# A change to a kernel

A Trainium2 kernel in Tile for eight cores. Each change is traced through the code before it is run; then its result is given, and at the end why.

## The inputs

From the reference program:

~~~python
D_MODEL = 1024
BATCH = 1
SEQ = 256
DEPTH = 2
MIX_WIDTH = D_MODEL
POOL_WIDTH = MIX_WIDTH // 2
POOL_WINDOWS = (2, 4, 8, 16)
N_POOL_GROUPS = len(POOL_WINDOWS)
POOL_GROUP = POOL_WIDTH // N_POOL_GROUPS
ATTN_WIDTH = MIX_WIDTH - POOL_WIDTH
HEAD_DIM = 64
N_HEADS = ATTN_WIDTH // HEAD_DIM
N_KV_HEADS = 2
GQA_GROUP = N_HEADS // N_KV_HEADS
WINDOW = 128
BLOCK = 128
Q_OFF = POOL_WIDTH
K_OFF = Q_OFF + N_HEADS * HEAD_DIM
V_OFF = K_OFF + N_KV_HEADS * HEAD_DIM
IN_WIDTH = V_OFF + N_KV_HEADS * HEAD_DIM
N_KEYS = 128
N_EXPERTS = N_KEYS * N_KEYS
PEER_HEADS = 8
PEER_TOPK = 16
D_KEY = 256
D_HALF = D_KEY // 2
PEER_CHUNK = 128
RMS_EPS = 1e-6
N_MOD = 6
kernel_name = "hybrid_pool_swa_peer_adaln_trunk"
_drawn_inputs = setup_float32
def setup_float32(seed: int = 0) -> dict:
    key = jax.random.key(0)
    ks = jax.random.split(key, 20)
    f32 = jnp.float32
    nrm = lambda k, shape, s: jax.random.normal(k, shape, f32) * s
    return {
        "x": nrm(ks[0], (BATCH, SEQ, D_MODEL), 1.0),
        "c": nrm(ks[1], (BATCH, D_MODEL), 1.0),
        "w_ada": nrm(ks[2], (DEPTH, D_MODEL, N_MOD * D_MODEL), 0.5 * D_MODEL ** -0.5),
        "b_ada": nrm(ks[3], (DEPTH, N_MOD * D_MODEL), 0.02),
        "norm1_g": 1.0 + nrm(ks[4], (DEPTH, D_MODEL), 0.05),
        "norm2_g": 1.0 + nrm(ks[5], (DEPTH, D_MODEL), 0.05),
        "w_in": nrm(ks[6], (DEPTH, D_MODEL, IN_WIDTH), D_MODEL ** -0.5),
        "pool_w": nrm(ks[7], (DEPTH, N_POOL_GROUPS, POOL_GROUP, POOL_GROUP), POOL_GROUP ** -0.5),
        "pool_scale": 1.0 + nrm(ks[8], (DEPTH, POOL_WIDTH), 0.1),
        "q_norm_g": 1.0 + nrm(ks[9], (DEPTH, HEAD_DIM), 0.05),
        "k_norm_g": 1.0 + nrm(ks[10], (DEPTH, HEAD_DIM), 0.05),
        "attn_sinks": nrm(ks[11], (DEPTH, N_HEADS), 0.5),
        "mix_norm_g": 1.0 + nrm(ks[12], (DEPTH, MIX_WIDTH), 0.05),
        "w_out": nrm(ks[13], (DEPTH, MIX_WIDTH, D_MODEL), MIX_WIDTH ** -0.5),
        "peer_wq": nrm(ks[14], (DEPTH, D_MODEL, PEER_HEADS * D_KEY), D_MODEL ** -0.5),
        "peer_subkeys": nrm(ks[15], (DEPTH, 2, N_KEYS, D_HALF), D_HALF ** -0.5),
        "peer_u": nrm(ks[16], (DEPTH, N_EXPERTS, D_MODEL), D_MODEL ** -0.5),
        "peer_v": nrm(ks[17], (DEPTH, N_EXPERTS, D_MODEL), PEER_HEADS ** -0.5),
    }
def setup_float32(seed=0):
    import zlib
    import numpy as np
    out = dict(_drawn_inputs(seed))
    spreads = {}
    factors = {'norm2_g': 3.08, 'q_norm_g': 5.081, 'k_norm_g': 5.027, 'attn_sinks': 8.0}
    for name, (base, spread) in spreads.items():
        noise = np.random.default_rng([zlib.crc32(name.encode()), seed]).standard_normal(out[name].shape)
        drawn = base * np.exp(spread * noise) if base else spread * noise
        out[name] = __import__('jax').numpy.asarray(drawn.astype(out[name].dtype))
    for name, factor in factors.items():
        out[name] = (out[name] * factor).astype(out[name].dtype)
    return out
def setup_inputs():
    return {k: jnp.asarray(v).astype(jnp.bfloat16) for k, v in setup_float32(0).items()}
~~~

## The kernel

This version passes the check below. Parts that the changes do not touch are left out, as marked.

~~~python
import numpy as np
from concourse import mybir
import concourse.bass as bass
AF = mybir.ActivationFunctionType
ALU = mybir.AluOpType
AX = mybir.AxisListType
BF = mybir.dt.bfloat16
F32 = mybir.dt.float32
F16 = mybir.dt.float16
U32 = mybir.dt.uint32
GROUP = [list(range(8))]
EPS = 1e-6
CORES = ("core_a", "core_b", "hbm")
WINDOWS = (2, 4, 8, 16)
NT = 16
def input_shard_spec():
    return {
        "w_ada": (None, None, CORES),
        "b_ada": (None, CORES),
        "peer_u": (None, CORES, None),
        "peer_v": (None, CORES, None),
    }
def bf16_np(a):
    import ml_dtypes
# ... lines 25 to 39 stand in the diff
        for hh in range(2):
            for q in range(128):
                h, t = q // NT, 128 * hh + NT * r + q % NT
                dist = t - key
# ... lines 44 to 59 stand in the diff
        nxt = []
        for g, n in live:
            done = False
            for _ in range(n):
                try:
                    next(g)
                except StopIteration:
                    done = True
                    break
            if not done:
                nxt.append((g, n))
        live = nxt
# ... lines 72 to 89 stand in the diff
        tc.psum_pool(name="psO", bufs=2) as psO,
    ):
# ... lines 92 to 143 stand in the diff
                big(w_in[l][:, i, :], ins["w_in"][l, 128 * i:128 * i + 128])
        def load_wout(l):
            pw[l] = wp.tile([128, 4, 128], BF, name="pw")
            big(pw[l][:], ins["pool_w"][l].rearrange("g c d -> c g d"))
            w_out[l] = wp.tile([128, 8, 1024], BF, name="w_out")
            for i in range(4):
                big(w_out[l][:, i, :], ins["w_out"][l, 128 * i:128 * i + 128])
            for g in range(2):
                for i in range(2):
                    big(w_out[l][g * 64:(g + 1) * 64, 4 + 2 * i:6 + 2 * i, :],
                        ins["w_out"][l, 512 + g * 256 + 128 * i:640 + g * 256 + 128 * i].rearrange("(h d) n -> d h n", d=64))
        def load_wq(l):
            subk[l] = wp.tile([128, 2, 128], BF, name="subk")
            big(subk[l][:], ins["peer_subkeys"][l].rearrange("p n d -> n p d"))
            wq[l] = wp.tile([128, 8, 2048], BF, name="wq")
            for i in range(8):
                for j in range(2):
                    big(wq[l][:, i, 1024 * j:1024 * j + 1024], ins["peer_wq"][l, 128 * i:128 * i + 128, 1024 * j:1024 * j + 1024])
        def load_v(l):
# ... lines 163 to 205 stand in the diff
        mixg = lambda l: sm[:, 40 + 8 * l:48 + 8 * l]
        psc = lambda l: sm[:, 56 + 4 * l:60 + 4 * l]
        qkg = cp.tile([128, 2], F32, name="qkg")
# ... lines 209 to 219 stand in the diff
                n = cc.remote_dma_broadcast_einops(dst_ap, src_ap, remote_sem=recv, **kw)
                cc.wait_inc(recv, n, acquire=[dst])
        GATHER = dict(repeat="R p f -> S p R f")
        A2A = dict(rearrange="R p S f -> S p R f")
        mod = {}
        def do_mod(l):
            pm = psG.tile([128, 512], F32, name="pg")
            for m in range(6):
                for k in range(8):
                    T_.matmul(pm[:, m:m + 1], wada[l][:, k, m * 128:(m + 1) * 128], cond[:, k:k + 1],
                              start=(k == 0), stop=(k == 7))
            mown = cp.tile([128, 6], F32, name=f"mown{l}")
            V_.tensor_add(mown[:], pm[:, 0:6], sm[:, 64 + 6 * l:70 + 6 * l])
            md = cp.tile([128, 8, 6], F32, name=f"mod{l}")
            exchange(md[:], md[:], mown[:], "mod", **GATHER)
            mf = md[:].rearrange("p r f -> p (r f)")
            A1 = cp.tile([128, 8], F32, name=f"A1_{l}")
            A2 = cp.tile([128, 8], F32, name=f"A2_{l}")
            V_.scalar_tensor_tensor(A1[:], mf[:, 8:16], 1.0, n1g(l), op0=ALU.add, op1=ALU.mult)
            V_.scalar_tensor_tensor(A2[:], mf[:, 32:40], 1.0, n2g(l), op0=ALU.add, op1=ALU.mult)
            mod[l] = dict(B1=mf[:, 0:8], A1=A1[:], g1=mf[:, 16:24], B2=mf[:, 24:32], A2=A2[:], g2=mf[:, 40:48])
            yield
        def bc(ap, n):
            return ap.unsqueeze(2).broadcast_to([128, ap.shape[1], n])
        H = [dict(), dict()]
        for hh in range(2):
            s = H[hh]
            s["qz"] = cp.tile([128, 2, 4, NT], F16, name=f"qz{hh}")
            s["sqz"] = cp.tile([128, 2, 4, NT], BF, name=f"sqz{hh}")
            P_.memset(s["qz"][:], 0.0)
            P_.memset(s["sqz"][:], 0.0)
        def new_hz(hh):
# ... lines 252 to 257 stand in the diff
        for k in range(2):
            S_.activation(xn[:, k, :], xall[:, k, :], AF.Square, accum_out=ssq[:, k:k + 1])
        rsqrt(rx[:], ssq[:], 1.0 / 1024, "x")
        for k in range(2):
            V_.tensor_scalar_mul(xn[:, k, :], xall[:, k, :], rx[:, k:k + 1])
        pt = psT.tile([128, 1024], BF, name="pt")
        for c in range(8):
            T_.transpose(pt[:, 32 * c:32 * c + 32], xown[:, 128 * c:128 * c + 128], ident[0:32, 0:32])
        for hh in range(2):
            xT = sp.tile([128, 8, NT], F32, name=f"xT{hh}")
            V_.tensor_copy(xT[:], pt[:, 0:256].rearrange("p (c h t) -> p c h t", h=2, t=NT)[:, :, hh, :])
            H[hh]["x"] = xT
        sinkr = cp.tile([128, 2], F32, name="sinkr")
        scs = {}
        for hh in range(2):
            scs[hh] = cp.tile([128, 257], F32, name=f"sc{hh}")
        def sinks_prep():
            pg = psG.tile([128, 512], F32, name="pg")
            T_.matmul(pg[:, 0:16], ones[0:1, :], sinks[:], start=True, stop=True)
            sinkp = cp.tile([128, 2, 8], F32, name="sinkp")
            V_.tensor_mul(sinkp[:], pg[:, 0:16].rearrange("p (a h) -> p a h", h=8),
                          hm[:, 0:8].unsqueeze(1).broadcast_to([128, 2, 8]))
            V_.reduce_sum(sinkr[:], sinkp[:], axis=AX.X)
        def h_first(hh):
            hz = new_hz(hh)
            pt = psT.tile([128, 1024], F16, name="pt")
            for c in range(8):
                T_.transpose(pt[:, 128 * c:128 * c + 128], xn[:, hh, c * 128:(c + 1) * 128], id16)
            for c in range(8):
                src = pt[:, 128 * c:128 * c + 128].rearrange("p (r t) -> p r t", t=NT)
                if c % 2 == 0:
                    V_.tensor_scalar(hz[:, 1:9, c, :], src, mod[0]["A1"][:, c:c + 1], mod[0]["B1"][:, c:c + 1],
                                     op0=ALU.mult, op1=ALU.add)
                else:
                    S_.activation(hz[:, 1:9, c, :], src, AF.Identity, bias=mod[0]["B1"][:, c:c + 1],
                                  scale=mod[0]["A1"][:, c:c + 1])
            yield
# ... lines 295 to 301 stand in the diff
            xa = sp.tile([128, 8, NT], F32, name=f"xa{hh}")
            V_.tensor_mul(xa[:], xt, bc(A, NT))
            r = sp.tile([128, NT], F32, name=f"rstd{hh}")
            rsqrt(r[:], p[:, 0:NT], 1.0 / 1024, hh)
            yield
            V_.tensor_mul(xa[:], xa[:], r[:].unsqueeze(1).broadcast_to([128, 8, NT]))
# ... lines 308 to 310 left out
        def M(l, hh):
            s, W = H[hh], w_in[l]
            hz = s["hz"]
            if hh == 0:
                P_.memset(hz[:, 0], 0.0)
                edge = sp.tile([128, 8, NT], F16, name="edge")
                V_.tensor_copy(edge[:], hz[:, 8])
                s["edge"] = edge
            else:
# ... lines 320 to 326 stand in the diff
            S_.activation(sqk[:], pk_[:, 0:128], AF.Square)
            yield
            for g in range(2):
                for hg in range(4):
                    o = 512 + 256 * g + 64 * hg
                    for c in range(8):
                        T_.matmul(pk_[64 * g:64 * g + 64, 256 + NT * hg:256 + NT * hg + NT], W[:, c, o:o + 64], hw[:, c, 1, :],
                                  start=(c == 0), stop=(c == 7))
                ss = slice(64 * g, 64 * g + 64)
                qsrc = pk_[ss, 256:320].rearrange("p (h t) -> p h t", h=4)
# ... lines 337 to 343 stand in the diff
            rsqrt(rr[:], pss[:, 0:3], 1.0 / 64, hh)
            for c in range(8):
                T_.matmul(pk_[:, 128:256], W[:, c, 1152:1280], hz[:, 1:9, c, :], start=(c == 0), stop=(c == 7))
            for g in range(4):
                for c in range(8):
                    T_.matmul(pk_[:, 320 + 32 * g:352 + 32 * g], W[:, c, 128 * g:128 * g + 128],
                              hw[:, c].rearrange("p s t -> p (s t)"), start=(c == 0), stop=(c == 7))
            yield
            rkb = sp.tile([128, 2, 64], F16, name=f"rkb{hh}")
            V_.tensor_copy(rkb[:], rr[:, 0:2].unsqueeze(2).broadcast_to([128, 2, 64]))
            kraw = sp.tile([128, 128], F16, name=f"kraw{hh}")
            S_.copy(kraw[:], pk_[:, 0:128])
            vT = sp.tile([128, 128], F16, name=f"vT{hh}")
            S_.copy(vT[:], pk_[:, 128:256])
            pT = sp.tile([128, 4, 32], F32, name="pT")
            S_.copy(pT[:].rearrange("p g t -> p (g t)"), pk_[:, 320:448])
            T_.matmul(pss[:, 128:256], rkb[:].rearrange("p g d -> p (g d)"), id16, start=True, stop=True)
            KT[hh] = sp.tile([128, 128], F16, name=f"KT{hh}")
            V_.tensor_mul(KT[hh][:], kraw[:], pss[:, 128:256])
            yield
            nk = 128 * (hh + 1)
            for kh in range(hh + 1):
                T_.matmul(pss[:, 256 + 128 * kh:384 + 128 * kh], s["qz"][:].rearrange("p g h t -> p (g h t)"), KT[kh][:],
                          start=True, stop=True)
            pt = psT.tile([128, 1024], F16, name="pt")
            T_.transpose(pt[:, 0:128], vT[:], id16)
            VT[hh] = sp.tile([128, 128], F16, name=f"VT{hh}")
            S_.copy(VT[hh][:], pt[:, 0:128])
            sc = scs[hh]
            V_.tensor_copy(sc[:, nk:nk + 1], sinkr[:, l:l + 1])
            V_.scalar_tensor_tensor(sc[:, 0:nk], pss[:, 256:256 + nk], rr[:, 2:3], bias[:, 128 * hh:128 * hh + nk],
                                    op0=ALU.mult, op1=ALU.add)
            nmx = sp.tile([128, 1], F32, name=f"nmx{hh}")
            V_.tensor_reduce(nmx[:], sc[:, 0:nk + 1], axis=AX.X, op=ALU.max, negate=True)
            yield
            pr = sp.tile([128, 257], F16, name=f"pr{hh}")
            den = sp.tile([128, 1], F32, name=f"den{hh}")
            S_.activation(pr[:, 0:nk + 1], sc[:, 0:nk + 1], AF.Exp, bias=nmx[:], accum_out=den[:])
            a2 = sp.tile([128, 4, 32], F32, name="a2")
            a4 = sp.tile([128, 4, 32], F32, name="a4")
            P_.tensor_add(a2[:, :, 1:32], pT[:, :, 1:32], pT[:, :, 0:31])
            P_.tensor_add(a4[:, 1:4, 3:32], a2[:, 1:4, 3:32], a2[:, 1:4, 1:30])
            P_.tensor_add(a2[:, 2:4, 7:32], a4[:, 2:4, 7:32], a4[:, 2:4, 3:28])
            P_.tensor_add(a4[:, 3, 16:32], a2[:, 3, 16:32], a2[:, 3, 8:24])
            P_.tensor_copy(a4[:, 0:3:2, 16:32], a2[:, 0:3:2, 16:32])
            P_.tensor_mul(a4[:, :, 16:32], a4[:, :, 16:32], inv[:, hh])
            pooled = sp.tile([128, 4, NT], F16, name=f"pooled{hh}")
            P_.tensor_sub(pooled[:], a4[:, :, 16:32], pT[:, :, 16:32])
            yield
            V_.reciprocal(den[:], den[:])
            V_.tensor_scalar_mul(pr[:, 0:nk], pr[:, 0:nk], den[:])
            pt = psT.tile([128, 1024], F16, name="pt")
            for kh in range(hh + 1):
                T_.transpose(pt[:, 128 * kh:128 * kh + 128], pr[:, 128 * kh:128 * kh + 128], id16)
            prT = sp.tile([128, 256], F16, name=f"prT{hh}")
# ... lines 399 to 405 stand in the diff
            for kh in range(hh + 1):
                T_.matmul(po[:, 0:128], VT[kh][:], prT[:, 128 * kh:128 * kh + 128], start=(kh == 0), stop=(kh == hh))
            for g in range(2):
                ss = slice(g * 64, g * 64 + 64)
                V_.tensor_copy(y[ss, 4:8, :], po[ss, g * 64:(g + 1) * 64].rearrange("p (h t) -> p h t", h=4))
            yield
            ysq = sp.tile([128, 8, NT], BF, name=f"ysq{hh}")
            S_.activation(ysq[:], y[:], AF.Square)
            for hf in range(2):
                for c in range(4):
                    T_.matmul(po[:, 256 + NT * hf:256 + NT * hf + NT], ones, ysq[:, 4 * hf + c, :], start=(c == 0), stop=(c == 3))
            V_.tensor_mul(y[:], y[:], bc(mixg(l), NT))
            yield
            ry = sp.tile([128, 2 * NT], F32, name=f"ry{hh}")
            rsqrt(ry[:], po[:, 256:256 + 2 * NT], 1.0 / 512, hh)
            yn = sp.tile([128, 8, NT], F16, name=f"yn{hh}")
# ... lines 422 to 428 stand in the diff
                              start=(k == 0), stop=(k == 7))
            x1 = sp.tile([128, 8, NT], F32, name=f"x1{hh}")
            V_.tensor_mul(x1[:], pm[:, 0:8 * NT].rearrange("p (c t) -> p c t", c=8), bc(mod[l]["g1"], NT))
            V_.tensor_add(x1[:], x1[:], s["x"][:])
            s["x1"] = x1
            yield
            h2 = sp.tile([128, 8, NT], F16, name=f"h2{hh}")
            yield from norm_mod(x1[:], mod[l]["A2"], mod[l]["B2"], h2[:], hh)
            s["h2"] = h2
            h2a = sp.tile([128, 8, 8, NT], F16, name=f"h2a{hh}", tag=f"hx{hh}")
            exchange(h2a[:], h2a[:].rearrange("p r c t -> p r (c t)"), h2[:].rearrange("p c t -> p (c t)"), f"q{hh}", **GATHER)
            s["h2a"] = h2a
        def subkeys(l):
            pt = psT.tile([128, 1024], BF, name="pt")
            for p in range(2):
                T_.transpose(pt[:, 128 * p:128 * p + 128], subk[l][:, p, :], ident)
            subT = sp.tile([128, 256], BF, name="subT")
            S_.copy(subT[:], pt[:, 0:256])
            subk[l] = subT
# ... lines 448 to 454 stand in the diff
                              start=(c == 0), stop=(c == 7))
                if j % 4 == 3:
                    yield
            qb = sp.tile([128, 2, 8, NT], F16, name=f"qb{hh}")
            S_.copy(qb[:].rearrange("p q h t -> p h q t"), pq[:, 0:256].rearrange("p (h q t) -> p h q t", q=2, t=NT))
            pS = psG.tile([128, 512], F32, name="pg")
            for p in range(2):
                T_.matmul(pS[:, 128 * p:128 * p + 128], qb[:, p].rearrange("p h t -> p (h t)"), subk[l][:, 128 * p:128 * p + 128],
                          start=True, stop=True)
            sS = sp.tile([128, 256], F32, name=f"sS{hh}")
            V_.tensor_copy(sS[:], pS[:, 0:256])
            s["sS"] = sS
            yield
        def R(l, hh):
# ... lines 469 to 473 left out
            for p in range(2):
                src, rep = sS[:, 128 * p:128 * p + 128], s2[:, 128 * p:128 * p + 128]
                V_.max(tv[:, p, 0:8], src)
                V_.max_index(ti[:, p, 0:8], tv[:, p, 0:8], src)
                yield
                V_.match_replace(rep, tv[:, p, 0:8], src, -1e30)
# ... lines 480 to 482 left out
            tif = sp.tile([128, 2, 16], F16, name="tif")
            S_.copy(tif[:], ti[:])
            cand = sp.tile([128, 256], F32, name="cand", tag="cand")
            V_.tensor_add(cand[:].rearrange("p (i j) -> p i j", i=16),
                          tv[:, 0, :].unsqueeze(2).broadcast_to([128, 16, 16]),
                          tv[:, 1, :].unsqueeze(1).broadcast_to([128, 16, 16]))
            yield
            bv = sp.tile([128, 16], F32, name="bv")
            bj = sp.tile([128, 16], U32, name="bj")
            c2 = sp.tile([128, 256], F32, name="c2", tag="s2")
            V_.max(bv[:, 0:8], cand[:])
            V_.match_replace(c2[:], bv[:, 0:8], cand[:], -1e30)
            yield
# ... lines 496 to 504 stand in the diff
            yield
            ku = sp.tile([128, 2, 16], U32, name="ku")
            V_.tensor_single_scalar(ku[:, 0, :], bj[:], 4, op=ALU.logical_shift_right)
            V_.tensor_single_scalar(ku[:, 1, :], bj[:], 15, op=ALU.bitwise_and)
            kf = sp.tile([128, 2, 16], F16, name="kf")
            V_.tensor_copy(kf[:], ku[:])
            yield
            L = sp.tile([128, 2, 16, 16], F16, name="L", tag="cand")
            for p in range(2):
                V_.tensor_tensor(L[:, p], kf[:, p, :].unsqueeze(1).broadcast_to([128, 16, 16]), iotaI, op=ALU.is_equal)
# ... lines 515 to 520 stand in the diff
            pkm = sp.tile([128, 3, 2, 16], F32, name="pkm")
            V_.tensor_mul(pkm[:], pk[:].unsqueeze(2).broadcast_to([128, 3, 2, 16]),
                          hm[:, 8:10].unsqueeze(1).unsqueeze(3).broadcast_to([128, 3, 2, 16]))
            pkt = sp.tile([128, 3, 2, 16], F32, name="pkt")
            V_.transpose(pkt[:].rearrange("p a x k -> p (a x k)"), pkm[:].rearrange("p a x k -> p (a x k)"))
            pkT = sp.tile([128, 3, NT], F16, name=f"pkT{hh}")
            V_.tensor_add(pkT[:], pkt[:, :, 0, :], pkt[:, :, 1, :])
# ... lines 528 to 535 stand in the diff
                V_.tensor_tensor(oh1[:], iotaB, tb(0), op=ALU.is_equal)
                yield
                V_.tensor_mul(oh1[:], oh1[:], tb(2))
                for bb in range(2):
                    pG = psO.tile([128, 512], F32, name="po")
                    for q in range(4):
                        t = 4 * bb + q
                        T_.matmul(pG[:, 128 * q:128 * q + 128], oh2[:, :, t], oh1[:, :, t], start=True, stop=True)
                    t0 = 8 * b + 4 * bb
                    S_.copy(Gs[:, :, t0:t0 + 4], pG[:].rearrange("p (q n) -> p n q", q=4))
                yield
            Gr = sp.tile([128, 8, 16, NT], F16, name=f"Gr{hh}")
# ... lines 548 to 551 left out
        def A(l, hh):
            s = H[hh]
            ge = sp.tile([128, 16, 128], F16, name=f"ge{hh}", tag=f"ge{hh}")
            for jj in range(4):
# ... lines 556 to 562 stand in the diff
            s["ge"] = ge
            yield
        def O(l, hh):
            s = H[hh]
            ge = s["ge"]
            for i in range(4):
                gv = ge[:, 4 * i:4 * i + 4, :].rearrange("p j (r t) -> p j r t", t=NT)
                V_.tensor_mul(gv, gv, s["Gr"][:, :, 4 * i:4 * i + 4, :].rearrange("p r j t -> p j r t"))
            oS = sp.tile([128, 8, 8, NT], F16, name="oS", tag="Gs")
            for cq in range(2):
                po = psO.tile([128, 512], F32, name="po")
                for q in range(4):
                    c = 4 * cq + q
                    for j in range(16):
                        T_.matmul(po[:, 128 * q:128 * q + 128], vw[l][:, j, 128 * c:128 * c + 128], ge[:, j, :],
                                  start=(j == 0), stop=(j == 15))
                    if q < 3:
                        yield
                dst = oS[:, :, 4 * cq:4 * cq + 4, :].rearrange("p s c t -> p c s t")
                src = po[:].rearrange("p (c s t) -> p c s t", c=4, t=NT)
                if cq == 0:
                    S_.copy(dst, src)
                else:
                    V_.tensor_copy(dst, src)
                yield
            oR = sp.tile([128, 8, 8, NT], F16, name=f"oR{hh}", tag=f"hx{hh}")
            exchange(oR[:], oR[:].rearrange("p r c t -> p r (c t)"), oS[:].rearrange("p s c t -> p s (c t)"), f"o{hh}", **A2A)
            s["oR"] = oR
            yield
        def N(l, hh):
            s = H[hh]
            oR = s["oR"]
            pf = psO.tile([128, 512], F32, name="po")
            for r in range(8):
                T_.matmul(pf[:, 0:128], id16, oR[:, r].rearrange("p c t -> p (c t)"), start=(r == 0), stop=(r == 7))
            x2 = sp.tile([128, 8, NT], F32, name=f"x2{hh}")
            V_.tensor_mul(x2[:], pf[:, 0:128].rearrange("p (c t) -> p c t", c=8), bc(mod[l]["g2"], NT))
            V_.tensor_add(x2[:], x2[:], s["x1"][:])
            s["x"] = x2
            yield
            if l == 0:
                hn = sp.tile([128, 8, NT], F16, name=f"hn{hh}")
                yield from norm_mod(x2[:], mod[1]["A1"], mod[1]["B1"], hn[:], hh)
                hz = new_hz(hh)
                exchange(hz[:, 1:9], hz[:, 1:9].rearrange("p r c t -> p r (c t)"), hn[:].rearrange("p c t -> p (c t)"),
                         f"h{hh}", **GATHER)
            else:
                xb = sp.tile([128, 8, NT], BF, name=f"xb{hh}")
                V_.tensor_copy(xb[:], x2[:])
                pt = psT.tile([128, 1024], BF, name="pt")
                for c in range(8):
                    T_.transpose(pt[0:NT, 128 * c:128 * c + 128], xb[:, c, :], ident)
                xo = sp.tile([NT, 1024], BF, name="xo", tag=f"xo{hh}")
                V_.tensor_copy(xo[:], pt[0:NT, :])
                s["xo"] = xo
                fin = wp.tile([NT, 8, 1024], BF, name=f"fin{hh}", tag=("w_in", "w_out")[hh])
# ... lines 619 to 649 stand in the diff
~~~

## The check

Each version is built for the chip and then run in the instruction-level simulator with its race detector on. The run must end, and the outputs must be finite and agree with the reference within bounds. A version can fail by a data race, a semaphore race, a deadlock, NaN or inf, wrong values, a read of memory that it has not written, or a refusal by the build. The simulator fills memory that was never written with NaN and refuses most reads of bytes that still belong to an earlier tile. Tile gives a tile its slot at its first write; tiles of one tag take their slots in the order in which the code first writes them, while other ready work may be reordered; a deadlock over slots is found when the kernel is built.

## Change 1, to the kernel above

~~~diff
--- before.py
+++ after.py
@@ -25,15 +25,15 @@
     return np.ascontiguousarray(a).astype(ml_dtypes.bfloat16)
 def tables():
     p = np.arange(128)
-    cst = np.zeros((128, 258), np.float32)
-    cst[:, 0:128] = np.eye(128)
-    cst[:, 128:256] = 1.0
-    cst[:, 256:258] = p[:, None] // 64 == np.arange(2)[None, :]
-    c16 = np.zeros((128, 128 + 256 + 1024), np.float32)
-    c16[:, 0:128] = np.eye(128)
-    c16[:, 128:384] = np.repeat(np.arange(16), 16)[None, :]
-    c16[:, 384:] = np.repeat(np.arange(128), 8)[None, :]
-    bias = np.zeros((8, 128, 384), np.float32)
+    a = np.zeros((128, 258), np.float32)
+    a[:, 0:128] = np.eye(128)
+    a[:, 128:256] = 1.0
+    a[:, 256:258] = p[:, None] // 64 == np.arange(2)[None, :]
+    b = np.zeros((8, 128, 1930), np.float32)
+    b[:, :, 0:256] = np.repeat(np.arange(16), 16)
+    b[:, :, 256:1280] = np.repeat(np.arange(128), 8)
+    b[:, :, 1664:1672] = p[:, None] // NT == np.arange(8)[None, :]
+    b[:, :, 1672:1674] = (p[:, None] // NT) % 2 == np.arange(2)[None, :]
     inv = np.zeros((8, 2, 4, NT), np.float32)
     key = np.arange(256)
     for r in range(8):
@@ -44,16 +44,16 @@
                 ok = (dist >= 0) & (dist < 128)
                 row = np.where(ok, -(2.0 ** -(h + 1)) * dist, -1e30)
                 if hh == 0:
-                    bias[r, q, 0:128] = row[0:128]
+                    b[r, q, 1280:1408] = row[0:128]
                 else:
-                    bias[r, q, 128:384] = row
+                    b[r, q, 1408:1664] = row
             for g, w in enumerate(WINDOWS):
                 for t in range(NT):
                     inv[r, hh, g, t] = 1.0 / min(128 * hh + NT * r + t + 1, w)
-    hm = np.zeros((128, 10), np.float32)
-    hm[:, 0:8] = p[:, None] // NT == np.arange(8)[None, :]
-    hm[:, 8:10] = (p[:, None] // NT) % 2 == np.arange(2)[None, :]
-    return cst, c16, bias.reshape(8 * 128, 384), inv.reshape(8, 128), hm
+    hi = bf16_np(inv).astype(np.float32)
+    b[:, :, 1674:1802] = hi.reshape(8, 1, 128)
+    b[:, :, 1802:1930] = (inv - hi).reshape(8, 1, 128)
+    return bf16_np(a), bf16_np(b.reshape(8 * 128, 1930))
 def run(*gens):
     live = [g if isinstance(g, tuple) else (g, 1) for g in gens]
     while live:
@@ -72,18 +72,14 @@
 def kernel(tc, ins, outs):
     nc = tc.nc
     out = outs[0]
-    cst_np, c16_np, bias_np, inv_np, hm_np = tables()
-    cst_d = nc.inline_tensor(bf16_np(cst_np), name="cst_tab")
-    c16_d = nc.inline_tensor(c16_np.astype(np.float16), name="c16_tab")
-    bias_d = nc.inline_tensor(bf16_np(bias_np), name="bias_tab")
-    inv_d = nc.inline_tensor(inv_np, name="inv_tab")
-    hm_d = nc.inline_tensor(hm_np, name="hm_tab")
+    a_np, b_np = tables()
+    a_d = nc.inline_tensor(a_np, name="a_tab")
+    b_d = nc.inline_tensor(b_np, name="b_tab")
     pid = nc.partition_id()
     with (
         tc.sbuf_pool(name="const", bufs=1) as cp,
         tc.sbuf_pool(name="wts", bufs=1) as wp,
         tc.sbuf_pool(name="work", bufs=1) as sp,
-        tc.sbuf_pool(name="stage", bufs=3) as up,
         tc.psum_pool(name="psT", bufs=2) as psT,
         tc.psum_pool(name="psA", bufs=2) as psA,
         tc.psum_pool(name="psG", bufs=2) as psG,
@@ -92,52 +88,43 @@
         V_, S_, P_, T_ = nc.vector, nc.scalar, nc.gpsimd, nc.tensor
         rows = cp.tile([80, 128], BF, name="rows")
         ld, ld2 = nc.sync.dma_start, nc.scalar.dma_start
+        epsc = cp.tile([128, 1], F32, name="epsc")
+        V_.memset(epsc[:], EPS)
+        S_.preload_act_table_set("natural_log_exp_and_others")
         ld(rows[0:8, :], ins["c"][0].rearrange("(r f) -> r f", f=128))
+        cst = cp.tile([128, 258], BF, name="cst")
+        ld(cst[:], a_d[:])
         ld(rows[64:76, :], ins["b_ada"].rearrange("l (r f) -> (l r) f", f=128))
-        cst = cp.tile([128, 258], BF, name="cst")
-        ld2(cst[:], cst_d[:])
-        ld(rows[8:24, :], ins["norm1_g"].rearrange("l (r f) -> (l r) f", f=128))
+        ld2(rows[8:24, :], ins["norm1_g"].rearrange("l (r f) -> (l r) f", f=128))
         ld2(rows[24:40, :], ins["norm2_g"].rearrange("l (r f) -> (l r) f", f=128))
         for l in range(2):
-            ld(rows[40 + 8 * l:44 + 8 * l, :], ins["mix_norm_g"][l, 0:512].rearrange("(r f) -> r f", f=128))
+            ld2(rows[40 + 8 * l:44 + 8 * l, :], ins["mix_norm_g"][l, 0:512].rearrange("(r f) -> r f", f=128))
             ld2(
                 rows[44 + 8 * l:48 + 8 * l, :].rearrange("h (g d) -> h g d", g=2),
                 ins["mix_norm_g"][l, 512:1024].rearrange("(g h d) -> h g d", g=2, h=4),
             )
-        ld(rows[56:64, :], ins["pool_scale"].rearrange("l (r f) -> (l r) f", f=128))
-        for g in range(2):
-            ld2(rows[76:78, g * 64:(g + 1) * 64], ins["q_norm_g"][:, :])
-            ld(rows[78:80, g * 64:(g + 1) * 64], ins["k_norm_g"][:, :])
+        ld2(rows[56:64, :], ins["pool_scale"].rearrange("l (r f) -> (l r) f", f=128))
+        for k, nm in enumerate(("q_norm_g", "k_norm_g")):
+            ld2(rows[76 + 2 * k:78 + 2 * k, :].rearrange("l (g d) -> l g d", g=2),
+                ins[nm][:, :].unsqueeze(1).broadcast_to([2, 2, 64]))
         xall = sp.tile([128, 2, 1024], BF, name="xall", tag="Gs")
-        for k in range(2):
-            ld2(xall[:, k, :], ins["x"][0, 128 * k:128 * k + 128, :])
         xown = sp.tile([32, 1024], BF, name="xown", tag="s2")
-        for k in range(2):
-            ld2(xown[NT * k:NT * k + NT, :], ins["x"][0, bass.ds(pid * NT + 128 * k, NT), :])
-        c16 = cp.tile([128, 1408], F16, name="c16")
-        ld2(c16[:], c16_d[:])
-        bias = cp.tile([128, 384], BF, name="bias")
-        ld2(bias[:], bias_d[bass.ds(pid * 128, 128), :])
+        tab = cp.tile([128, 1930], BF, name="tab")
         sinks = cp.tile([1, 16], BF, name="sinks")
-        ld2(sinks[:], ins["attn_sinks"].rearrange("l h -> (l h)")[None, :])
-        hm = cp.tile([128, 10], F32, name="hm")
-        ld2(hm[:], hm_d[:])
-        inv = cp.tile([128, 2, 4, NT], F32, name="inv")
-        ld2(inv[:].rearrange("p a g t -> p (a g t)"), inv_d[bass.ds(pid, 1), :].broadcast_to([128, 128]))
         wada, w_in, w_out, wq, vw, subk, pw, uT = {}, {}, {}, {}, {}, {}, {}, {}
         ada = wp.tile([128, 2, 8, 768], BF, name="ada", tag="vw")
         recent = []
         def big(dst, src):
             d = ld(dst, src)
             recent.append(d.ins.name)
-            if len(recent) > 3:
-                tc.add_manual_dep(d.ins, recent[-4], mybir.DependencyInfo(
+            if len(recent) > 4:
+                tc.add_manual_dep(d.ins, recent[-5], mybir.DependencyInfo(
                     mybir.DependencyClass.Sync, mybir.DependencyReason.DATA), reason="few loads in flight")
         def load_ada(l):
             wada[l] = ada[:, l]
-            for i in range(4):
-                big(wada[l][:, 2 * i:2 * i + 2, :],
-                    ins["w_ada"][l, 256 * i:256 * i + 256].rearrange("(c p) n -> p c n", p=128))
+            for i in range(2):
+                (ld if l == 0 else big)(wada[l][:, 4 * i:4 * i + 4, :],
+                    ins["w_ada"][l, 512 * i:512 * i + 512].rearrange("(c p) n -> p c n", p=128))
         def load_win(l):
             w_in[l] = wp.tile([128, 8, 1280], BF, name="w_in")
             for i in range(8):
@@ -163,43 +150,53 @@
             vw[l] = wp.tile([128, 16, 1024], BF, name="vw", tag="vw")
             for i in range(16):
                 big(vw[l][:, i, :], ins["peer_v"][l, 128 * i:128 * i + 128])
+        def load_u(l):
+            uT[l] = wp.tile([128, 16, 1024], BF, name="uT")
+            for j in range(16):
+                big(uT[l][:, j, :], ins["peer_u"][l, 128 * j:128 * j + 128])
         def U(l):
-            uT[l] = wp.tile([128, 16, 8, 128], BF, name="uT")
             for j in range(16):
-                us = up.tile([128, 1024], BF, name="us")
-                big(us[:], ins["peer_u"][l, 128 * j:128 * j + 128])
                 pt = psT.tile([128, 1024], BF, name="pt")
                 for c in range(8):
-                    T_.transpose(pt[:, 128 * c:128 * c + 128], us[:, 128 * c:128 * c + 128], ident)
-                    if c == 3:
-                        yield
-                dst = uT[l][:, j].rearrange("p c e -> p (c e)")
+                    T_.transpose(pt[:, 128 * c:128 * c + 128], uT[l][:, j, 128 * c:128 * c + 128], ident)
                 if j % 4 == 0:
-                    V_.tensor_copy(dst, pt[:])
+                    V_.tensor_copy(uT[l][:, j, :], pt[:])
                 else:
-                    S_.copy(dst, pt[:])
+                    S_.copy(uT[l][:, j, :], pt[:])
                 yield
         ident = cst[:, 0:128]
         ones = cst[:, 128:256]
         blk2 = cst[:, 256:258]
-        id16 = c16[:, 0:128]
-        iotaI = c16[:, 128:384].rearrange("p (i k) -> p i k", k=16)
-        iotaB = c16[:, 384:1408].rearrange("p (n t) -> p n t", t=8)
+        iotaI = tab[:, 0:256].rearrange("p (i k) -> p i k", k=16)
+        iotaB = tab[:, 256:1280].rearrange("p (n t) -> p n t", t=8)
+        bias = tab[:, 1280:1664]
+        hm = tab[:, 1664:1674]
         load_ada(0)
+        ld(xall[:], ins["x"][0].rearrange("(k p) d -> p k d", p=128))
+        for k in range(2):
+            ld2(xown[NT * k:NT * k + NT, :], ins["x"][0, bass.ds(pid * NT + 128 * k, NT), :])
+        ld(tab[:], b_d[bass.ds(pid * 128, 128), :])
+        ld(sinks[:], ins["attn_sinks"].rearrange("l h -> (l h)")[None, :])
         load_win(0)
         load_wout(0)
         load_wq(0)
+        load_u(0)
         load_ada(1)
-        epsc = cp.tile([128, 1], F32, name="epsc")
-        V_.memset(epsc[:], EPS)
+        id16t = cp.tile([128, 128], F16, name="id16")
+        V_.tensor_copy(id16t[:], ident)
+        id16 = id16t[:]
+        inv = cp.tile([128, 2, 4, NT], F32, name="inv")
+        P_.tensor_add(inv[:].rearrange("p a g t -> p (a g t)"), tab[:, 1674:1802], tab[:, 1802:1930])
         sm = cp.tile([128, 80], F32, name="sm")
         pt = psT.tile([128, 1024], BF, name="pt")
         T_.transpose(pt[:, 0:80], rows[:, :], ident[0:80, 0:80])
         V_.tensor_copy(sm[:], pt[:, 0:80])
         cond = cp.tile([128, 8], F16, name="cond")
         ce = cp.tile([128, 8], F32, name="ce")
-        S_.activation(ce[:], sm[:, 0:8], AF.Tanh, scale=0.5)
-        V_.tensor_scalar(ce[:], ce[:], 0.5, 0.5, op0=ALU.mult, op1=ALU.add)
+        V_.tensor_scalar(ce[:], sm[:, 0:8], -1.0, 80.0, op0=ALU.mult, op1=ALU.min)
+        S_.activation(ce[:], ce[:], AF.Exp)
+        V_.tensor_scalar_add(ce[:], ce[:], 1.0)
+        V_.reciprocal(ce[:], ce[:])
         V_.tensor_mul(cond[:], ce[:], sm[:, 0:8])
         n1g = lambda l: sm[:, 8 + 8 * l:16 + 8 * l]
         n2g = lambda l: sm[:, 24 + 8 * l:32 + 8 * l]
@@ -209,11 +206,11 @@
         V_.scalar_tensor_tensor(qkg[:], sm[:, 76:78], 0.125, sm[:, 78:80], op0=ALU.mult, op1=ALU.mult)
         def rsqrt(dst, src, scale, key):
             n = 1
-            for s in dst.shape[1:]:
-                n *= s
+            for s_ in dst.shape[1:]:
+                n *= s_
             tmp = sp.tile([128, n], F32, name=f"rs{n}_{key}")
-            S_.activation(tmp[:], src, AF.Sqrt, bias=epsc[:], scale=scale)
-            V_.reciprocal(dst, tmp[:])
+            S_.activation(tmp[:], src, AF.Ln, bias=epsc[:], scale=scale)
+            S_.activation(dst, tmp[:], AF.Exp, scale=-0.5)
         def exchange(dst, dst_ap, src_ap, stream, **kw):
             with tc.collective(replica_groups=GROUP, shared_outs=[dst], sems=1, stream=stream) as cc:
                 (recv,) = cc.sems
@@ -252,6 +249,9 @@
             hz = sp.tile([128, 9, 8, NT], F16, name=f"hz{hh}", tag=f"hx{hh}")
             H[hh]["hz"] = hz
             return hz
+        def tables_for(name):
+            S_.preload_act_table_set(name)
+        E = mybir.EngineType
         ssq = cp.tile([128, 2], F32, name="ssq")
         rx = cp.tile([128, 2], F32, name="rx")
         xn = sp.tile([128, 2, 1024], F16, name="xn", tag="ge0")
@@ -295,7 +295,7 @@
         def norm_mod(xt, A, B, h, hh):
             sq = sp.tile([128, 8, NT], BF, name=f"sq{hh}")
             S_.activation(sq[:], xt, AF.Square)
-            p = psG.tile([128, 512], F32, name="pg")
+            p = (psG, psA)[hh].tile([128, 512], F32, name=("pg", "pa")[hh])
             for c in range(8):
                 T_.matmul(p[:, 0:NT], ones, sq[:, c, :], start=(c == 0), stop=(c == 7))
             yield
@@ -320,7 +320,7 @@
                 V_.tensor_copy(hz[:, 0], H[0]["edge"][:])
             hw = sp.tile([128, 8, 2, NT], F16, name=f"hw{hh}")
             V_.tensor_copy(hw[:], hz[:, bass.ds(pid, 2), :, :].rearrange("p s c t -> p c s t"))
-            pk_ = psG.tile([128, 512], F32, name="pg")
+            pk_ = (psG, psA)[hh].tile([128, 512], F32, name=("pg", "pa")[hh])
             for c in range(8):
                 T_.matmul(pk_[:, 0:128], W[:, c, 1024:1152], hz[:, 1:9, c, :], start=(c == 0), stop=(c == 7))
             sqk = sp.tile([128, 128], BF, name=f"sqk{hh}")
@@ -337,7 +337,7 @@
                 S_.activation(s["sqz"][ss, g], qsrc, AF.Square)
                 V_.tensor_scalar_mul(s["qz"][ss, g], qsrc, qkg[ss, l:l + 1])
                 yield
-            pss = psG.tile([128, 512], F32, name="pg")
+            pss = (psG, psA)[hh].tile([128, 512], F32, name=("pg", "pa")[hh])
             T_.matmul(pss[:, 0:2], sqk[:], blk2, start=True, stop=True)
             T_.matmul(pss[:, 2:3], s["sqz"][:].rearrange("p g h t -> p (g h t)"), ones[:, 0:1], start=True, stop=True)
             rr = sp.tile([128, 3], F32, name=f"rr{hh}")
@@ -399,7 +399,7 @@
             V_.tensor_copy(prT[:, 0:nk], pt[:, 0:nk])
             yield
             y = sp.tile([128, 8, NT], F32, name=f"y{hh}")
-            po = psG.tile([128, 512], F32, name="pg")
+            po = (psG, psA)[hh].tile([128, 512], F32, name=("pg", "pa")[hh])
             for g in range(4):
                 T_.matmul(po[:, 128 + NT * g:128 + NT * g + NT], pw[l][:, g, :], pooled[:, g, :], start=True, stop=True)
             V_.tensor_mul(y[:, 0:4, :], po[:, 128:192].rearrange("p (g t) -> p g t", g=4), bc(psc(l), NT))
@@ -422,7 +422,7 @@
             V_.tensor_mul(yn[:].rearrange("p (a c) t -> p a c t", a=2), y[:].rearrange("p (a c) t -> p a c t", a=2),
                           ry[:].rearrange("p (a t) -> p a t", a=2).unsqueeze(2).broadcast_to([128, 2, 4, NT]))
             yield
-            pm = psG.tile([128, 512], F32, name="pg")
+            pm = (psG, psA)[hh].tile([128, 512], F32, name=("pg", "pa")[hh])
             for c in range(8):
                 for k in range(8):
                     T_.matmul(pm[:, NT * c:NT * c + NT], w_out[l][:, k, c * 128:c * 128 + 128], yn[:, k, :],
@@ -448,7 +448,7 @@
             yield
         def Q(l, hh):
             s = H[hh]
-            pq = psA.tile([128, 512], F32, name="pa")
+            pq = psG.tile([128, 512], F32, name="pg")
             for j in range(16):
                 for c in range(8):
                     T_.matmul(pq[:, NT * j:NT * j + NT], wq[l][:, c, 128 * j:128 * j + 128], s["h2"][:, c, :],
@@ -496,9 +496,10 @@
             V_.max(bv[:, 8:16], c2[:])
             nb = sp.tile([128, 1], F32, name="nb")
             gs = sp.tile([128, 1], F32, name="gs")
-            V_.tensor_scalar_mul(nb[:], bv[:, 0:1], -1.0)
+            V_.tensor_scalar_mul(nb[:], bv[:, 0:1], -0.5)
             pk = sp.tile([128, 3, 16], F32, name="pk")
-            S_.activation(pk[:, 2, :], bv[:], AF.Exp, bias=nb[:], accum_out=gs[:])
+            th = sp.tile([128, 2, 16], F32, name="th")
+            S_.activation(th[:, 0, :], bv[:], AF.Tanh, bias=nb[:], scale=0.5)
             yield
             V_.max_index(bj[:, 0:8], bv[:, 0:8], cand[:])
             V_.max_index(bj[:, 8:16], bv[:, 8:16], c2[:])
@@ -515,6 +516,10 @@
                 V_.tensor_mul(L[:, p], L[:, p], tif[:, p, :].unsqueeze(2).broadcast_to([128, 16, 16]))
                 yield
             V_.reduce_sum(pk[:, 0:2, :], L[:].rearrange("p q i k -> p q k i"), axis=AX.X)
+            V_.tensor_scalar(th[:, 1, :], th[:, 0, :], -1.0, 1.0, op0=ALU.mult, op1=ALU.add)
+            V_.reciprocal(th[:, 1, :], th[:, 1, :])
+            V_.scalar_tensor_tensor(pk[:, 2, :], th[:, 0, :], 1.0, th[:, 1, :], op0=ALU.add, op1=ALU.mult)
+            V_.reduce_sum(gs[:], pk[:, 2, :], axis=AX.X)
             V_.reciprocal(gs[:], gs[:])
             V_.tensor_scalar_mul(pk[:, 2, :], pk[:, 2, :], gs[:])
             yield
@@ -528,8 +533,8 @@
             yield
             Gs = sp.tile([128, 128, NT], F16, name="Gs", tag="Gs")
             for b in range(2):
-                oh1 = sp.tile([128, 128, 8], F16, name="oh1")
-                oh2 = sp.tile([128, 128, 8], F16, name="oh2")
+                oh1 = sp.tile([128, 128, 8], F16, name="oh1", bufs=2)
+                oh2 = sp.tile([128, 128, 8], F16, name="oh2", bufs=2)
                 tb = lambda a: pkT[:, a, 8 * b:8 * b + 8].unsqueeze(1).broadcast_to([128, 128, 8])
                 V_.tensor_tensor(oh2[:], iotaB, tb(1), op=ALU.is_equal)
                 yield
@@ -556,7 +561,7 @@
                 pa = psA.tile([128, 512], F32, name="pa")
                 for q in range(4):
                     for c in range(8):
-                        T_.matmul(pa[:, 128 * q:128 * q + 128], uT[l][:, 4 * jj + q, c, :], s["h2a"][:, :, c, :],
+                        T_.matmul(pa[:, 128 * q:128 * q + 128], uT[l][:, 4 * jj + q, 128 * c:128 * c + 128], s["h2a"][:, :, c, :],
                                   start=(c == 0), stop=(c == 7))
                     yield
                 S_.activation(ge[:, 4 * jj:4 * jj + 4, :].rearrange("p j t -> p (j t)"), pa[:], AF.Gelu)
@@ -619,31 +624,41 @@
                 exchange(fin[:], fin[:], xo[:], f"h{hh}", **GATHER)
                 ld(out[0, 128 * hh:128 * hh + 128].rearrange("(r p) d -> p r d", p=NT), fin[:])
             yield
-        run(do_mod(0))
-        run(h_first(0))
-        sinks_prep()
-        run(M(0, 0))
-        run(subkeys(0))
-        run(h_first(1))
-        run(Q(0, 0))
-        run(do_mod(1))
-        run((R(0, 0), 2), M(0, 1), U(0))
-        load_v(0)
-        load_win(1)
-        load_wout(1)
-        run(Q(0, 1))
-        load_wq(1)
-        run((R(0, 1), 1), chain(A(0, 0), O(0, 0), A(0, 1)))
-        run(N(0, 0), O(0, 1))
-        load_v(1)
-        run(M(1, 0))
-        run(subkeys(1))
-        run(Q(1, 0), N(0, 1))
-        run((R(1, 0), 2), M(1, 1), U(1))
-        run(Q(1, 1))
-        run((R(1, 1), 1), chain(A(1, 0), O(1, 0), A(1, 1)))
-        run(N(1, 0), O(1, 1))
-        run(N(1, 1))
+        LNEXP, GELU = "natural_log_exp_and_others", "gelu_and_others"
+        with tc.manual_schedule(engines={E.PE, E.Activation, E.DVE}):
+            run(do_mod(0))
+            sinks_prep()
+            run(h_first(0))
+            run(h_first(1))
+            run(M(0, 0), M(0, 1))
+            tables_for(GELU)
+            run(subkeys(0))
+            run(Q(0, 0))
+            run(R(0, 0), chain(Q(0, 1), U(0)))
+            run(do_mod(1))
+            load_v(0)
+            load_win(1)
+            load_wout(1)
+            load_wq(1)
+            run((R(0, 1), 1), (chain(A(0, 0), A(0, 1)), 2))
+            load_u(1)
+            tables_for(LNEXP)
+            run(O(0, 0))
+            run(O(0, 1), late(N(0, 0), 5))
+            load_v(1)
+            run(M(1, 0), late(N(0, 1), 3))
+            run(subkeys(1))
+            run(Q(1, 0), M(1, 1))
+            tables_for(GELU)
+            run(R(1, 0), chain(Q(1, 1), U(1)))
+            run((R(1, 1), 1), (chain(A(1, 0), A(1, 1)), 2))
+            run(O(1, 0))
+            run(O(1, 1), late(N(1, 0), 5))
+            run(N(1, 1))
+def late(gen, n):
+    for _ in range(n):
+        yield
+    yield from gen
 def chain(*gens):
     for g in gens:
         yield from g
~~~

### Trace

1. The diff, in order.
 - `tables()` packs everything into `a` [128, 258] and `b` [8, 128, 1930]; all tables become bf16.
 - The pool `stage` and its three `us` slots go. The tiles `c16`, `bias`, `hm` go, and the DMA into `inv`. `tab` and `id16t` come. Loads move between queues.
 - `big` allows one more load in flight. `load_ada` uses two loads. `load_u` writes `uT`, and `U` transposes it in place.
 - SiLU now uses Exp, `rsqrt` uses Ln and Exp, and gates use Tanh.
 - M and norm_mod take `psG` for hh=0 and `psA` for hh=1; Q moves to `psG`.
 - `oh1`, `oh2` get `bufs=2`.
 - A manual schedule on PE, Activation and DVE replaces the run list, with `late`.

2. Columns of `b`: iotaI 0:256, iotaB 256:1280, bias 1280:1664, hm 1664:1674, hi 1674:1802, lo 1802:1930. The views use the same bounds. For hh=0 the bias slice 0:128 is `b` 1280:1408; for hh=1, 128:384 is 1408:1664. Are bf16 values exact enough? Integers to 127 fit in eight significant bits, so `is_equal` against fp16 keys is exact. The bias was already bf16. `inv` is hi plus lo, leaving an error near 2^-17 relative. The values hold.

3. Who writes `tab` and `id16` before use? `ld(tab[:], b_d[bass.ds(pid * 128, 128), :])` stands before the `P_.tensor_add` that forms `inv`. `V_.tensor_copy(id16t[:], ident)` follows the load of `cst`. `epsc` is set ahead of its first reader. GpSimd reads only SBUF here, so its operands are legal. `rows[76:80]` are filled by two loads, [2, 2, 64] each, matching "l (g d)" with g=2; rows 0 to 80 stay covered.

4. Space per partition: 2816 + 768 + 40 + 6144 = 9768 bytes go. 3860 + 256 + 128 + 4096 = 8340 come. `uT` is 32768 either way. The total falls.

5. `U` in place: `T_.transpose(pt[:, 128c...], uT[l][:, j, 128c...])` for eight c, then a copy back to `uT[l][:, j, :]`. The copy reads all of `pt`, so it follows all eight reads of row j. Column block c then has d on partitions and experts on columns, and A takes `uT[l][:, 4 * jj + q, 128 * c:128 * c + 128]`, the same layout. Trips j=0, 7 and 15 touch only their own row. U(0) ends before A(0, 0) begins. `load_u(1)` is written after A(0, 1), so its slot of `uT` frees on reads that precede it.

6. Weight loads: does the `recent[-5]` chain close a cycle with slots? `load_v(0)` needs `ada`, last read in do_mod(1), which is written before it. `load_win(1)` and `load_wout(1)` need M(0, 1), done; `load_wq(1)` needs Q(0, 1), done in the chain; `load_v(1)` needs O(0, 1), done. Each load waits only on earlier text, so the chain runs forward.

7. PSUM slots. For M(0, 0) beside M(0, 1): each has its own pool of two. `pk_` and `pss` are live together; `pk_` ends at the copy into `pT`; `pss` ends at the scores, before `po`; then `po` and `pm`, then `p`. Two banks suffice. Both use `psT`, but each `pt` is written and copied out within one segment. Q(0, 1) holds `pq` and `pS`, while R uses `psO`. Q(1, 0) on `psG` runs beside M(1, 1) on `psA`. N(0, 1) uses `psO` and `psA` beside M(1, 0) on `psG`.

8. O(0, 1) with `late(N(0, 0), 5)`: the first four steps of O finish cq=0, the fifth begins cq=1, and N starts in round 6. `po` of cq=1 and `pf` are two slots of `psO`; the older `po` was copied out in step 4. No third is needed.

9. Shared SBUF names in the lockstep run of M(0, 0) and M(0, 1): `pT`, `a2`, `a4` have one slot. M(0, 1) writes its `pT` with `S_.copy` in the same round as M(0, 0), while the readers of the first `pT` are three rounds later in the text. Could Activation stop there for ever? Those readers are `P_.tensor_add` to `P_.tensor_sub`, and GpSimd is not among `engines={E.PE, E.Activation, E.DVE}`. They need only the first `pT`, `inv`, and the slots `a2`, `a4`, `pooled0`; nothing after the blocked copy. GpSimd can run them at once, and the slot frees. The second `a2` and `a4` wait on GpSimd alone. The wait ends.

10. Data between the halves: M(0, 1) reads `edge`, `KT[0]` and `VT[0]`. `run` advances M(0, 0) first in every round, and the halves yield alike, so each name is set before its reader. In layer 1, M(1, 0) is complete before M(1, 1) starts. `edge` of layer 1 is first written after M(0, 1) read the old one.

11. Tag `hx0` goes hz, h2a, oR, hz: the readers of each end in the text before the next is written (A(0, 0) before O(0, 0), the `pf` matmuls before the new hz). `hx1` goes likewise, with N(0, 1) beside M(1, 0), which reads only hz of half 0. Tag `Gs`: both R end before O(0, 0) writes `oS`. The lines of R's exchange into `Gr` are left out.

12. Arithmetic. With t = tanh((bv - bv0)/2), (1 + t)/(1 - t) is exp(bv - bv0). `nb` is -0.5 bv0 and `scale=0.5`, so the argument is right. It is never positive, so 1 - t lies in [1, 2] and the reciprocal is finite; the first gate is 1, so `gs` is at least about 1. SiLU is capped by `ALU.min` at 80, and exp(80) is finite in fp32. Ln sees a mean square plus `epsc`, which is positive; Exp of -0.5 Ln is the inverse root.

13. Tables: Ln and Exp share the natural-log set. The Trainium skill's ScalarE page does not list Tanh in `gelu_and_others`, but says the compiler back end puts a load before each activation that needs one, so a missing function there costs time. The preloads stand in Activation's own order.

14. In manual order a two-input DVE op such as `V_.tensor_mul(sinkp...)` takes one PSUM input and one SBUF input, within the PSUM page's limit of one tensor input from PSUM. The new `V_.reduce_sum(gs[:], pk[:, 2, :])` is fp32 throughout.

15. Weighing: no fault is found that is certain on any schedule. The riskiest new access is the second `pT` in the lockstep M; the GpSimd readers of the first, outside the fixed order, close it. What remains open is the builder's acceptance of `manual_schedule`, `preload_act_table_set` and `bufs=2`, on which nothing printed speaks against. The forecast is a pass.

Verdict before the run: it passes the check (chance of passing: 79 in 100).

### Result

The version passed the check.

## Why change 1 passed

A near version read memory that it had not written, or went out of bounds:

~~~text
concourse.bass_interp.WorkerFailure: Worker process crashed during simulation: 1 (exit code 1), 2 (exit code 1), 3 (exit code 1), 4 (exit code 1), 5 (exit code 1), 6 (exit code 1), 7 (exit code 1), 8 (exit code 1)
Worker 1 raised ValueError: xown_141: access pattern [[16384, 2], [1, 16384]] at element offset 0, with 2-byte elements, spans bytes [0, 32768) of each partition, counted from the tensor's first byte there, but the tensor's bytes there are [0, 2048). On trn2 a run past the end does not wrap into the next partition: it lands on whatever is allocated after the tensor in the same one. Keep the access inside the tensor, or allocate one tensor that covers the whole range
[cut]
~~~

From that version to this one:

~~~diff
--- before.py
+++ after.py
@@ -91,5 +91,4 @@
         epsc = cp.tile([128, 1], F32, name="epsc")
         V_.memset(epsc[:], EPS)
-        warm = cp.tile([128, 1], F32, name="warm")
         S_.preload_act_table_set("natural_log_exp_and_others")
         ld(rows[0:8, :], ins["c"][0].rearrange("(r f) -> r f", f=128))
@@ -175,6 +174,6 @@
         load_ada(0)
         ld(xall[:], ins["x"][0].rearrange("(k p) d -> p k d", p=128))
-        ld(xown[:].rearrange("(k t) d -> k t d", k=2),
-           ins["x"][0].rearrange("(k r t) d -> k r t d", k=2, t=NT)[:, bass.ds(pid, 1)].squeeze(1))
+        for k in range(2):
+            ld2(xown[NT * k:NT * k + NT, :], ins["x"][0, bass.ds(pid * NT + 128 * k, NT), :])
         ld(tab[:], b_d[bass.ds(pid * 128, 128), :])
         ld(sinks[:], ins["attn_sinks"].rearrange("l h -> (l h)")[None, :])
~~~

The easiest place to break was the load of `xown`, a [32, 1024] bf16 tile with 2048 bytes in each partition. The passing code fills it with two DMAs, `ld2(xown[NT * k:NT * k + NT, :], ...)`, each over 16 partitions: dim 0 of the pattern is the partition, and no later dim steps one.

The near version used a single load through `xown[:].rearrange("(k t) d -> k t d", k=2)`. There dim 0 is k, and t, a step of one partition, becomes a later dim. The message prints `[[16384, 2], [1, 16384]]`: step 16384 is 16 rows of 1024, count 2, and t and d merge into one run of 16384 elements. At 2 bytes that is 32768 bytes in one partition against 2048. The rule comes from the message and agrees with the Trainium skill's DMA page: the partition comes from dim 0 only, and a run past the end lands on whatever follows in the same partition.

The `warm` tile, also removed, has no reader in the lines shown and plays no part in the message. The other risk, one-slot `pT` in the lockstep M, closes because its GpSimd readers lie outside the manual order.

The trace in hindsight. The forecast was right, but the deciding place was not examined: no step names `xown`, although the diff moves its two loads. Steps 7 to 9, on PSUM pools and the single `pT`, carry the verdict. Step 6 does not list `load_ada(1)`, written before any `run`, but its conclusion holds: that load fills the other half of `ada` and waits only on earlier loads. False: step 9 puts the readers of the first `pT` three rounds later; they are two rounds later, since the round that writes `pT` ends after `KT[hh]`, the next holds the scores, and the one after that holds the `P_.tensor_add` lines. The argument about GpSimd does not depend on that count. Step 4 recounts: 2816 + 768 + 40 + 6144 = 9768, leaving out `inv`, present in both; 3860 + 256 + 128 + 4096 = 8340. Step 15 left the acceptance of `manual_schedule`, `preload_act_table_set` and `bufs=2` open; the pass settles it for the builder. Table contents in step 13 stay unsettled for the chip.

To carry over. When DMAs into an SBUF tile are merged or split, check that only dim 0 of the SBUF-side pattern steps partitions, and compare the bytes that the remaining dims span with the tile's bytes per partition.
